# A change to a kernel

A Trainium2 kernel in raw Bass. Each change is traced through the code before it is run; then its result is given, and at the end why.

## The inputs

From the reference program:

~~~python
D_MODEL = 1024
BATCH = 1
SEQ = 256
DEPTH = 1
D_MIX = 1024
HG_HEADS = 4
HG_KDIM = 128
HG_VDIM = 128
HG_WIDTH = HG_HEADS * HG_VDIM
HG_CHUNK = 64
SW_HEADS = 4
SW_HDIM = 64
SW_WIDTH = SW_HEADS * SW_HDIM
SW_PATTERNS = ((128, 1), (512, 4), (2048, 16))
SW_BLOCK = 128
RK_HEADS = 4
RK_HDIM = 64
RK_WIDTH = RK_HEADS * RK_HDIM
RK_DECAY_LORA = 64
RK_AAA_LORA = 64
RK_MV_LORA = 32
RK_GATE_LORA = 128
RK_GN_EPS = 64e-5
HG_IN = 4 * HG_WIDTH
SW_IN = 3 * SW_WIDTH
RK_IN = 3 * RK_WIDTH + RK_DECAY_LORA + RK_AAA_LORA + RK_GATE_LORA
N_IN = HG_IN + SW_IN + RK_IN
D_FF = 2816
CONV_W = 3
PLE_DIM = 256
NORM_EPS = 1e-6
MEM_LEN = 256
EPS = 1e-6
NEG_INF = -1e30
CONV_WIDTH = 512
CONV_KERNEL = 31
NSA_HEADS = 8
HEAD_DIM = 64
NSA_WIDTH = NSA_HEADS * HEAD_DIM
NSA_KV_GROUPS = 2
HEADS_PER_GROUP = NSA_HEADS // NSA_KV_GROUPS
KV_WIDTH = NSA_KV_GROUPS * HEAD_DIM
MIX_WIDTH = CONV_WIDTH + NSA_WIDTH
ROT_DIM = HEAD_DIM // 4
ROPE_THETA = 500000.0
CMP_BLOCK = 32
CMP_STRIDE = 16
def setup_inputs(seed=0):
    out = dict(first_inputs(seed))
    for name, value in second_inputs(seed + 1).items():
        if name != "x":
            out[name + "_2"] = value
    return out
def setup_inputs(seed=0):
    import zlib
    import numpy as np
    out = dict(_drawn_inputs(seed))
    spreads = {}
    factors = {'norm_mix_g': 3.71,
     'norm_ffn_g': 4.109,
     'norm_ple_g': 8.0,
     'final_norm_g': 2.787,
     'hgrn_gnorm_g': 7.196,
     'rwkv_w2': 8.0,
     'rwkv_a0': 4.623,
     'rwkv_a2': 5.119,
     'rwkv_k_k': 6.656,
     'rwkv_k_a': 4.307,
     'rwkv_ln_w': 8.0,
     'rwkv_ln_b': 8.0,
     'ffn_conv_b': 4.439,
     'mix_norm_g_2': 5.917,
     'conv_dw_b_2': 3.35,
     'conv_ln_g_2': 6.249,
     'conv_ln_b_2': 7.512,
     'cmp_pos_2': 8.0,
     'cmp_b1_2': 8.0,
     'cmp_b2_2': 8.0,
     'mem_q_norm_g_2': 8.0,
     'mem_kv_norm_g_2': 8.0,
     'peer_norm_g_2': 8.0,
     'peer_w_q_2': 4.173,
     'peer_sub_keys_2': 4.145,
     'peer_u_2': 4.582,
     'peer_v_2': 4.157,
     'final_norm_g_2': 2.823}
    for name, (base, spread) in spreads.items():
        noise = np.random.default_rng([zlib.crc32(name.encode()), seed]).standard_normal(out[name].shape)
        drawn = base * np.exp(spread * noise) if base else spread * noise
        out[name] = jnp.asarray(drawn.astype(out[name].dtype))
    for name, factor in factors.items():
        out[name] = (out[name] * factor).astype(out[name].dtype)
    return out
~~~

## The kernel

This version passes the check below. Parts that the changes do not touch are left out, as marked.

~~~python
import concourse.bass as bass
import numpy as np
from concourse import mybir
from contextlib import ExitStack
F32 = mybir.dt.float32
F32R = mybir.dt.float32r
I32 = mybir.dt.int32
U32 = mybir.dt.uint32
ALU = mybir.AluOpType
ACT = mybir.ActivationFunctionType
AX = mybir.AxisListType
P = 128
T = 256
TT = T // P
D = 1024
KD = D // P
CW = 512
UNIT = 1024
UNITS = 4
EPS = 1e-6
NEG = -1e30
HG_H, HG_K, HG_C = 4, 128, 64
RK_H, RK_N, RK_C = 4, 64, 64
# ... lines 24 to 29 left out
CONV_K, CONV_T = 31, 4
CONV_PE = 20
NSA_H, NSA_G, NSA_D = 8, 2, 64
# ... lines 33 to 41 left out
EARLY = EARLY_SELECT + EARLY_GATES
# ... lines 43 to 50 left out
BY_HALVES = ((0, 0), (0, 1), (1, 0), (1, 1), (0, 2), (0, 3), (1, 2), (1, 3))
# ... lines 52 to 55 left out
STREAM = {}
# ... lines 57 to 60 left out
    STREAM[_name] = (_at, _count)
# ... lines 62 to 64 left out
    plan, at = {}, 0
# ... lines 66 to 80 left out
    first = []
    for level in range(LEVELS):
        b = 2 << level
        left, right = i % b < b // 2, i % b >= b // 2
# ... lines 85 to 108 left out
        self.sem, self.chained, self.n, self.steps, self.known = sem, chained, 0, [], {}
        self.strand, self.last = "main", {"main": 0}
    def now(self):
        return (self.sem, self.last[self.strand])
    def wait(self, *needs):
        for need in needs:
            if need is None or need[1] <= 0:
                continue
            sem, value = need
            if self.known.get(id(sem), 0) < value:
                self.known[id(sem)] = value
                self.steps.append(lambda e, sem=sem, value=value: e.wait_ge(sem, value))
    def do(self, f, *needs, own=None):
        self.wait(*needs)
        if self.chained if own is None else own:
            self.wait(self.now())
        self.n += 1
        self.last[self.strand] = self.n
        self.steps.append(lambda e: f(e).then_inc(self.sem, 1))
        return self.now()
    def quiet(self, f, *needs):
        self.wait(*needs)
        self.steps.append(f)
# ... lines 132 to 136 left out
        self.pairs, self.free, self.strand = pairs, [()] * (2 * len(pairs)), "main"
        self.turn = {"main": 0}
        self.range = {"main": (4, 4)}
    def take(self, n=1):
        lo, count = self.range[self.strand]
        turn = self.turn[self.strand]
        if n == 2 and turn % 2:
            turn += 1
        at = lo + turn % count
        self.turn[self.strand] = turn + n
        needs = [x for b in range(at, at + n) for x in self.free[b]]
        return at, self.pairs[at // 2][:, at % 2 * 512:(at % 2 + n) * 512], needs
    def release(self, at, n, *tokens):
        for b in range(at, at + n):
            self.free[b] = tokens
def build(nc, stream, cols, rows, consts0, consts1, consts2, x, mem, positions, small_w, cmp_w1, cmp_w2, peer_keys, p_t, out):
    ctx = ExitStack()
    with ctx:
        def sb(name, shape, dt=F32):
            return ctx.enter_context(nc.sbuf_tensor(name, shape, dt))
        def sem(name):
            return ctx.enter_context(nc.semaphore(name))
        raw = [sb(f"raw{i}", [P, UNIT]) for i in range(UNITS)]
        w_hi = [sb(f"w_hi{i}", [P, UNIT], F32R) for i in range(2)]
        w_lo = [sb(f"w_lo{i}", [P, UNIT], F32R) for i in range(2)]
        x_hi, x_lo = sb("x_hi", [P, KD, T], F32R), sb("x_lo", [P, KD, T], F32R)
# ... lines 163 to 171 left out
        ps_chunk = [ctx.enter_context(nc.psum_tensor(f"ps_chunk{i}", [P, 1024], F32)) for i in range(2)]
        ps_misc = ctx.enter_context(nc.psum_tensor("ps_misc", [P, 4, 512], F32))
        misc = ps_misc[:, :, :].rearrange("p b n -> p (b n)")
        banks = Banks([ps_chunk[0][:, :], ps_chunk[1][:, :], misc[:, 0:1024], misc[:, 1024:2048]])
        s_w = [sem(f"s_w{i}") for i in range(UNITS)]
        s_hi1, s_hi = sem("s_hi1"), sem("s_hi")
        s_lo1, s_lo = sem("s_lo1"), sem("s_lo")
        s_use1, s_use = sem("s_use1"), sem("s_use")
        s_ev = sem("s_ev")
# ... lines 181 to 187 left out
        def c(name, i=0, n=1):
            return col[:, COLS[name][0] + i:COLS[name][0] + i + n]
# ... lines 190 to 212 left out
        chunk_at = [0]
# ... lines 214 to 218 left out
        def mm(out, lhsT, rhs, start=True, stop=True):
            return lambda e: e.matmul(out, lhsT, rhs, start=start, stop=stop, skip_group_check=True)
# ... lines 221 to 293 left out
        def over_chunks(lane, first, count, body):
            def run(e):
# ... lines 296 to 299 left out
                pairs = (end - n) // 2
# ... lines 301 to 310 left out
        def split_hi(e, q, n, width=CW):
            e.wait_ge(s_w[q], n * 16 + 16)
            for part, used_up, made in ((0, s_use1, s_hi1), (1, s_use, s_hi)):
                if not isinstance(n, int) or UNITS * n + q >= 2:
                    e.wait_ge(used_up, n * UNITS + (q - 1))
                s = slice(part * CW, part * CW + width)
                e.activation(w_hi[q % 2][:, s], raw[q][:, s], ACT.Copy).then_inc(made, 1)
        def split_lo(e, q, n, parts=(0, 1), width=CW):
            for part, high, made in [((0, s_hi1, s_lo1), (1, s_hi, s_lo))[i] for i in parts]:
                e.wait_ge(high, n * UNITS + (q + 1))
                s = slice(part * CW, part * CW + width)
                e.tensor_tensor(w_lo[q % 2][:, s], raw[q][:, s], w_hi[q % 2][:, s].bitcast(F32),
                                ALU.subtract).then_inc(made, 1)
        halves_of_unit = ((0, s_lo1, s_use1), (1, s_lo, s_use))
        split_ahead = [1]
        def split_chunks(first, count, act_hooks=(), dve_hooks=(), more=0, ahead=2):
            begin = split_ahead[0]
            split_ahead[0] = ahead
            for lane, split, hooks in ((act, split_hi, act_hooks), (dve, split_lo, dve_hooks)):
# ... lines 330 to 340 left out
                def run(e, body=body, split=split, hooks=hooks):
                    body(e, first, 0, False, begin)
                    n, end = first + 1, first + count + min(more, 1)
                    pairs = (end - n) // 2
# ... lines 345 to 358 left out
                    else:
                        for hook in hooks:
                            if hook:
                                hook(e, (n - 1) % 2, n - 1)
                        for q in range(1, ahead):
                            split(e, q, n)
# ... lines 365 to 401 stand in the diff
                        last.then_inc(used_up, 1)
            over_chunks(pe, first, count, body)
            return first, count
        s_eva = sem("s_eva")
        out_of_dense, half_out_of_dense = [0], [0]
        def woven_split(u):
            if not split_up_to[0] == u < dense_end[0]:
                return
            split_up_to[0] += 1
            width = widths.get(u // UNITS, CW)
# ... lines 412 to 418 stand in the diff
            def run(e):
                e.wait_ge(made, u + 1)
                if token_major:
# ... lines 422 to 451 stand in the diff
                for b in ((0, 1) if token_major and q == UNITS - 1 else (q // 2,) if not token_major and q % 2 else ()):
                    def run(e, b=b):
                        e.wait_ge(s_use, u + 1)
                        s = slice(b * CW, b * CW + width)
                        e.activation(evac(n)[:, s], ps_chunk[n % pairs][:, s],
                                     func(n)).then_inc((s_eva, s_ev)[b], 1)
                    act.quiet(run)
                    if b == 0:
                        half_out_of_dense[0] = n + 1
# ... lines 461 to 467 stand in the diff
                        products(u, part, some)
                        if (part, some) == (0, 0):
                            woven_split(u + 1)
                        yield
                evacuate(u)
                if u % UNITS == UNITS - 1:
                    out_of_dense[0] = chunk_at[0] = u // UNITS + 1
        split_up_to, dense_end, dense_number = [0], [UNITS * STREAM["w_out"][0] + 1], {}
        def dense_again(first, end):
            split_up_to[0], dense_end[0] = UNITS * first + split_ahead[0], UNITS * end + 1
            split_ahead[0] = 1
            pool.wait((s_lo1, split_up_to[0]))
        def evacuated(n, *lanes):
# ... lines 481 to 483 left out
            for lane in lanes:
                lane.wait((s_ev, n))
        def half_evacuated(n, *lanes):
# ... lines 487 to 489 left out
            for lane in lanes:
                lane.wait((s_eva, dense_number[n - 1]))
        def copy_hook(first, dst):
            def hook(e, slot, m):
                e.wait_ge(s_use, m * UNITS + UNITS)
                at = m - first
                e.activation(dst(at) if isinstance(at, int) else dst(bass.ds(at, 1)), ps_chunk[slot][:, :],
                             ACT.Copy).then_inc(s_ev, 1)
# ... lines 498 to 500 left out
        PART, BIAS, ROOT, INV = 0, 4, 6, 8
        diagonal = picks[:, 0, :].rearrange("p (t n) -> p t n", t=TT)
        s_part, s_sum = sem("s_part"), sem("s_sum_h")
# ... lines 504 to 509 left out
        def inverse_root(squared, bias, *needs, scale=1.0 / D):
            made = []
            for t in range(TT):
                root = act.do(lambda e, t=t: e.activation(ss[:, ROOT + t:ROOT + t + 1], ss[:, 2 + t:3 + t], ACT.Sqrt,
                                                          scale=scale, bias=bias(t)), squared[t], *needs, own=False)
                dve.do(lambda e, t=t: e.reciprocal(ss[:, INV + t:INV + t + 1], ss[:, ROOT + t:ROOT + t + 1]), root)
                made.append(dve.do(lambda e, t=t: e.tensor_scalar(diagonal[:, t, :], ident, ss[:, INV + t:INV + t + 1],
                                                                  None, ALU.mult)))
            return made
        def keep_warm(n):
            at, ps, free = banks.take()
            pe.wait(*free)
            for _ in range(n):
# ... lines 523 to 538 stand in the diff
            for i, s in enumerate(srcs):
                done = pe.do(lambda e, i=i, s=s: e.transpose(ps[0:rows_out, i * P:(i + 1) * P], s, ident),
                             *needs, *free)
            tokens = evac(ps[0:rows_out, 0:len(srcs) * P], done)
# ... lines 543 to 563 stand in the diff
                if lane is act:
                    return (act.do(lambda e: e.activation(dst, ps, ACT.Copy), done),)
                return (dve.do(lambda e: e.tensor_copy(dst, ps), done),)
            return evac
        def softmax(products, heads, length, scale, add, mult, gate, weights, needs, stats):
# ... lines 569 to 583 left out
            if mult is None and length >= P:
                v = dve.do(lambda e: e.tensor_scalar(top, top, -1.0, None, ALU.mult))
                yield
                for hd in range(heads):
                    a = act.do(lambda e, hd=hd: e.activation(weights[:, hd, :], weights[:, hd, :], ACT.Exp,
                                                             bias=top[:, hd:hd + 1], accum_out=den[:, hd:hd + 1]),
                               v, own=False)
# ... lines 591 to 602 left out
            dve.do(lambda e: e.reciprocal(den, den))
            if gate is not None:
                dve.do(lambda e: e.tensor_tensor(den, den, gate, ALU.mult))
# ... lines 606 to 611 stand in the diff
                if m == first:
                    e.wait_ge(s_use, m * UNITS + UNITS)
                    e.tensor_tensor(h[:, :, 0:CW], h[:, :, 0:CW],
                                    ps_chunk[slot][:, :].rearrange("p (t n) -> p t n", t=TT), ALU.add).then_inc(s_ev, 1)
# ... lines 616 to 623 stand in the diff
                e.sem_inc(s_ev, 1)
            def first_squares(e, slot, m):
                if m == first:
                    e.wait_ge(s_ev, first + 1)
                    for t in range(TT):
                        e.activation(xn[:, t, 0:CW], h[:, t, 0:CW], ACT.Square,
                                     accum_out=ss[:, PART + t:PART + t + 1]).then_inc(s_part, 1)
                    e.activation(ss[:, 15:16], c("one"), ACT.Sqrt)
            split_chunks(first, count, act_hooks=(None, first_squares), dve_hooks=(add,))
# ... lines 633 to 638 stand in the diff
                e.wait_ge(s_use, first * UNITS + 6)
                e.tensor_tensor(h[:, :, 0:CW], h[:, :, 0:CW],
                                ps_chunk[first % 2][:, :].rearrange("p (t n) -> p t n", t=TT), ALU.add).then_inc(s_ev, 1)
            def first_squares(e):
                e.wait_ge(s_ev, first + 1)
                for t in range(TT):
                    e.activation(xn[:, t, 0:CW], h[:, t, 0:CW], ACT.Square,
                                 accum_out=ss[:, PART + t:PART + t + 1]).then_inc(s_part, 1)
                e.activation(ss[:, 15:16], c("one"), ACT.Sqrt)
# ... lines 648 to 655 stand in the diff
                e.sem_inc(s_ev, 1)
# ... lines 657 to 678 stand in the diff
        added_by = {}
        def half_of_x(src, half, t):
            def evac(ps, done):
                hi, lo = (a[:, 4 * half:4 * half + 4, t * P:(t + 1) * P] for a in (x_hi, x_lo))
                ps = ps.rearrange("p (k n) -> p k n", n=P)
                a = act.do(lambda e: e.activation(hi, ps, ACT.Copy), done, own=False)
                return (dve.do(lambda e: e.tensor_tensor(lo, ps, hi.bitcast(F32), ALU.subtract), a, own=False),)
            return turn([src[:, t, k * P:(k + 1) * P] for k in range(4)], [dve.now()], evac)
        def normed_x(gain, added, *bias_made, warm=12):
# ... lines 688 to 694 stand in the diff
        strict, inclusive, head_ones = masks[:, 7, :], masks[:, 8, :], masks[:, 9, :]
        restart = k1[:, 10 * P:10 * P + D]
        sw_held = k1[:, 10 * P + D:10 * P + D + 512].rearrange("p (t n) -> p t n", t=TT)
# ... lines 698 to 704 left out
        keep_warm(18)
        prepare_root()
        squared = [square(t, slice(0, D), 2 + t, have_x[t]) for t in range(TT)]
# ... lines 708 to 719 stand in the diff
        zi, zg = (Z[:, n, :].rearrange("p (t n) -> p t n", t=TT) for n in (5, 6))
        zv = Z[:, 7, :].rearrange("p (t n) -> p t n", t=TT)
        base = used[0]
        def hgrn():
            K, LF, B, KL = cut(D), cut(D), cut(D), cut(D)
# ... lines 725 to 742 left out
            for level in range(-1, LEVELS):
                if level < 0:
                    q_l, k_l, mask, v = zq, K, masks[:, 6, :], dve.now()
                else:
                    b = 2 << level
                    view = lambda a, b=b: a.rearrange("p (m b) -> p m b", b=b)
                    left = lambda a, b=b, view=view: view(a)[:, :, 0:b // 2]
# ... lines 750 to 776 left out
            last = view(B)[:, :, HG_C - 1:HG_C]
# ... lines 778 to 871 left out
        def rwkv():
# ... lines 873 to 876 left out
            U, RH = picks[:, 2, :], cut(T)
# ... lines 878 to 1109 left out
        def memory_tokens():
# ... lines 1111 to 1119 left out
            v = dve.do(lambda e: e.tensor_scalar(h[:, 0, :], h[:, 0, :], ss[:, 4:5], None, ALU.mult))
            a = act.do(lambda e: e.activation(h[:, 1, :], h[:, 1, :], ACT.Copy, scale=ss[:, 5:6]), a)
            yield
# ... lines 1123 to 1130 stand in the diff
        kv = nc.dram_tensor("memory_kv", [4, P, UNIT], F32, kind="Internal").ap()
        s_kv = [sem(f"s_kv{slot}") for slot in range(2)]
        tokens_turned, first_chunks_read = [], []
# ... lines 1134 to 1140 stand in the diff
            yield from dense(*STREAM["w_in token"], True, lambda n: Z[:, n, :])
            yield
            while not (tokens_turned and first_chunks_read):
                yield "early"
            k_first, v_first = STREAM["mem_k"][0], STREAM["mem_v"][0]
            for first, token_major in ((k_first, False), (v_first, True)):
                for n in (first, first + 1):
                    act.wait(*first_chunks_read, *[(s_kv[n % 2], 16)] * (n > k_first + 1))
                    yield from dense(n, 1, token_major, lambda n: Z[:, n % 2, :], *tokens_turned)
                    act.quiet(lambda e, n=n: e.dma_start(kv[n - k_first], Z[:, n % 2, :]).then_inc(s_kv[n % 2], 16),
# ... lines 1151 to 1154 left out
        weave(MIXERS_ORDER, dense=(0, 2, dense_chunks()), rwkv=(4, 4, rwkv()), hgrn=(2, 2, hgrn_and_windows()),
              memory=(0, 2, memory_tokens()))
        act.wait((s_kv[0], 32), (s_kv[1], 32))
        dve.wait((s_lo1, dense_end[0]))
        fence()
        x_again = load("x_again", h[:, :, :], x.rearrange("(t p) n -> p t n", p=P))
        plain = lambda k: c("one")
# ... lines 1162 to 1166 left out
        def ffn(added):
            phase("ffn", ("GT_hi", [P, NF, T], F32R), ("GT_lo", [P, NF, T], F32R), ("arena", [P, 8192], F32))
            GT_hi, GT_lo = places["GT_hi"], places["GT_lo"]
            UC = cut(2, 4, T)
# ... lines 1171 to 1174 left out
            s_tap, s_sum, s_gv, s_gt = (sem(n) for n in ("s_tap", "s_sum", "s_gv", "s_gt"))
            def newest_tap(e, slot, m):
                i = m - first
                e.wait_ge(s_use, m * UNITS + UNITS)
                if not isinstance(i, int) or i > 1:
                    e.wait_ge(s_gv, i - 1)
                for piece in range(4):
                    at = i * 16 + (tap0 + 4 * piece)
                    last = e.activation(UC[:, slot, piece, :], ps_chunk[slot][:, piece * T:(piece + 1) * T],
# ... lines 1184 to 1227 left out
            PL = cut(2 * T)
# ... lines 1229 to 1231 left out
            for k in range(2):
                piece = PL[:, k * T:(k + 1) * T]
# ... lines 1234 to 1239 left out
        def ffn_down(GT_hi, GT_lo, s_gl, first, count, into_p):
            pe.wait(into_p, *[x for b in range(4, 8) for x in banks.free[b]])
            places["ple"] = cut(2 * D)
            def rows_of(e, u, x, k, out, begin, end):
                for half, made, used_up in halves_of_unit:
                    e.wait_ge(made, UNITS * first + u + 1)
                    for t in range(TT):
                        last = product3(e, out(t, half), [a[:, k, t * P:(t + 1) * P] for a in x],
                                        [w[u % 2][:, half * CW:(half + 1) * CW] for w in (w_hi, w_lo)], begin, end)
                    last.then_inc(used_up, 1)
# ... lines 1250 to 1259 left out
            pe.wait((s_ev, first))
            pe.steps.append(down)
            act.wait((s_use, UNITS * first + 2))
# ... lines 1263 to 1266 left out
            def half_sum(t, half):
                cols = slice(half * CW, (half + 1) * CW)
                return dve.do(lambda e: e.tensor_tensor(h[:, t, cols], h[:, t, cols], ps_chunk[t][:, cols], ALU.add),
                              own=False)
            dve.wait((s_use1, UNITS * (first + count)))
            half_sums = [half_sum(t, 0) for t in range(TT)]
            squared = [square(t, slice(0, CW), PART + t, half_sums[t]) for t in range(TT)]
            dve.wait((s_use, UNITS * (first + count)))
            half_sums = [half_sum(t, 1) for t in range(TT)]
            dve.quiet(lambda e: e.sem_inc(s_ev, count), half_sums[-1])
            bias_made = dve.do(lambda e: e.tensor_scalar(ss[:, BIAS:BIAS + TT], ss[:, PART:PART + TT], 1.0 / D, EPS,
# ... lines 1278 to 1283 left out
        def ple_and_norm(added):
            ple = places["ple"].rearrange("p (t n) -> p t n", t=TT)
            gate = cut(TT, D)
# ... lines 1287 to 1301 stand in the diff
                e.sem_inc(s_ev, 1)
                e.activation(ss[:, 15:16], c("one"), ACT.Sqrt)
            def gated_sum(e, slot, m):
                at = m - first
                cols = halves[at]
                if at == 0:
                    e.wait_ge(s_ev, first + 1)
# ... lines 1309 to 1325 left out
            def first_squares(e, slot, m):
                if m == first:
                    cols = halves[0]
                    for src, made, at, over in ((h, s_ple_sum, PART, gate), (xn, s_gain, 10, ple)):
                        for t in range(TT):
                            e.wait_ge(made[t], 1)
                            e.activation(over[:, t, cols], src[:, t, cols], ACT.Square,
                                         accum_out=ss[:, at + t:at + t + 1]).then_inc(s_square, 1)
            s_ple, s_gate, s_square, s_bias = (sem(n) for n in ("s_ple", "s_gate", "s_square", "s_bias"))
            s_ple_sum, s_gain = ([sem(f"s_{n}{t}") for t in range(TT)] for n in ("ple_sum", "gain"))
            dve.wait(have_gain)
            split_chunks(first, count, act_hooks=(hook, first_squares), dve_hooks=(gated_sum,))
            squared = []
# ... lines 1339 to 1356 left out
        squared = ple_and_norm(added)
        def mixers_2():
# ... lines 1359 to 1372 left out
            x_parts, normed_ends = {}, []
# ... lines 1374 to 1393 left out
        def conv_module(Z2, first, x_parts):
            pad = CONV_K - 1
            U = cut(CONV_T, T + pad)
# ... lines 1397 to 1440 left out
            def taps_by_dve():
                for j in range(CONV_PE, CONV_K):
                    for k in range(CONV_T):
# ... lines 1444 to 1446 left out
                        tap, src = taps[:, k, j:j + 1], U[:, k, j:j + T]
# ... lines 1448 to 1461 left out
            def layer_norm(ready):
                YT, SQ = (xn[:, i, :].rearrange("p (t n) -> p t n", t=TT) for i in range(2))
# ... lines 1464 to 1480 left out
                SF = SQ.rearrange("p t n -> p (t n)")
                for b in range(2):
                    def evac(ps, done, b=b):
                        for i in range(2):
                            k = 2 * b + i
                            last = act.do(lambda e, k=k, i=i: e.activation(
                                SF[:, k * T:(k + 1) * T], ps[:, i * T:(i + 1) * T], ACT.Silu, scale=c("conv_ln_g_2", k),
# ... lines 1488 to 1494 stand in the diff
            return taps_by_pe(), taps_by_dve()
        def nsa(Z2, first, causal, seen, seen_add, inv, pos_raw, cmpw1, cmpw2, begin, x_parts):
# ... lines 1497 to 1517 left out
            made = {}
# ... lines 1519 to 1529 left out
            def rope(x, count, four):
# ... lines 1531 to 1533 left out
                dve.wait(made["angles"])
# ... lines 1535 to 1538 left out
            def queries():
# ... lines 1540 to 1544 left out
                two_pi, high = 2 * np.pi, 6.28125
# ... lines 1546 to 1587 left out
                    def evac(ps, done, m=m):
                        ps = ps.rearrange("p (m t) -> p m t", t=T)
                        act.do(lambda e: e.activation(XK[0:64, m:m + 2, :], ps[0:64, :, :], ACT.Copy), done)
                        return (act.do(lambda e: e.activation(XK[64:128, m:m + 2, 0:T - 1], ps[64:128, :, 1:T], ACT.Copy)),)
# ... lines 1592 to 1753 left out
        def peer_select(added, *ends):
# ... lines 1755 to 1764 left out
            AU, BASE = cut(2, T), cut(2, T)
# ... lines 1766 to 1865 left out
        early = nc.dram_tensor("early_rows", [EARLY, P, T], F32, kind="Internal").ap()
# ... lines 1867 to 1997 left out
        def peer_experts():
# ... lines 1999 to 2109 left out
            for half, done in ((0, s_use1), (1, s_use)):
                dve.wait((done, u0 + 2 * rest + 2))
                added = [dve.do(lambda e, t=t, half=half: e.tensor_tensor(
# ... lines 2113 to 2136 left out
        for lane in work:
# ... lines 2138 to 2174 left out
    parts = {}
# ... lines 2176 to 2187 left out
    for n, units in (("q", feature_units), ("k", feature_units), ("v", token_units), ("o", token_units)):
# ... lines 2189 to 2192 left out
    for name, (first, count) in STREAM.items():
# ... lines 2194 to 2205 left out
        at, n = COLS[name]
        cols[:, at:at + n] = value
    tiles = lambda v: v.reshape(-1, P).T
    for name, (at, n) in COLS.items():
# ... lines 2210 to 2221 left out
    for name, (at, n) in ROWS_1.items():
# ... lines 2223 to 2247 left out
~~~

## The check

Each version is built for the chip and then run in the instruction-level simulator with its race detector on. The run must end, and the outputs must be finite and agree with the reference within bounds. A version can fail by a data race, a semaphore race, a deadlock, NaN or inf, wrong values, a read of memory that it has not written, or a refusal by the build. The simulator fills memory that was never written with NaN and refuses most reads of bytes that still belong to an earlier tile. The race detector takes semaphore waits and drains, with what follows from them, as order. Queue order serves between TensorE's matmuls and transposes, except in the row-tile case below; on another engine it does not order a compute instruction's write after an earlier compute instruction's read, whatever the distance. It also counts as data races, when nothing orders them, two engines on one PSUM bank and 32-partition quadrant, reads included; two matmuls from different row tiles of one tiling mode into one bank and quadrant; and two Pool instructions in which different Q7 cores both read or both write the same 16 partitions, the cores being counted from each operand's start partition. A wait on an engine's compute instruction covers its earlier compute instructions. Most reads of SBUF or PSUM bytes last written under another tensor's name are refused, padding included.

## Change 1, to the kernel above

~~~diff
--- before.py
+++ after.py
@@ -365,37 +365,82 @@
                 lane.wait((s_ev, first))
                 lane.steps.append(run)
             chunk_at[0] = first + count
-        def product3(e, o, stationary, moving, start, stop):
-            for i, (a, b) in enumerate(((0, 0), (1, 0), (0, 1))):
+        def product3(e, o, stationary, moving, start, stop, low_x=None):
+            for i, (a, b) in enumerate(((0, 0), (1, 0), (0, 1)) if low_x is None else ((0, 0), (0, 1), (1, 0))):
+                if i == 2 and low_x is not None:
+                    e.wait_ge(*low_x)
                 last = e.matmul(o, stationary[a], moving[b], start=start and i == 0, stop=stop and i == 2,
+                                skip_group_check=True)
+            return last
+        def high_x(e, o, w, k, start):
+            for i, a in enumerate(w):
+                e.matmul(o, a[:, k * P:(k + 1) * P], x_hi[:, k, :], start=start and i == 0, stop=False,
+                         skip_group_check=True)
+        def low_x(e, o, w, tiles, made):
+            for k in tiles:
+                e.wait_ge(*made[k][1])
+                last = e.matmul(o, w[0][:, k * P:(k + 1) * P], x_lo[:, k, :], start=False, stop=k == KD - 1,
                                 skip_group_check=True)
             return last
         def room(e, n):
             if not isinstance(n, int) or n > 1:
                 e.wait_ge(s_ev, n - 1)
+        s_tile, tiles_made = sem("s_tile"), [0]
         def multiply(name, token_major, by_k=()):
             first, count = STREAM[name]
-            def made_x(e, n, k):
-                if isinstance(n, int) and n == first and by_k and k % 2 == 0:
-                    for sem, value in by_k[k // 2]:
-                        e.wait_ge(sem, value)
+            if token_major:
+                tiles_made[0] += 1
+            def first_two(e, slot, n):
+                units = [(ps_chunk[slot][:, q * T:(q + 1) * T], (w_hi[q], w_lo[q])) for q in range(2)]
+                for k in range(KD):
+                    e.wait_ge(*by_k[k][0])
+                    for q, (o, w) in enumerate(units):
+                        if k % 4 == 0:
+                            e.wait_ge(halves_of_unit[k // 4][1], n * UNITS + (q + 1))
+                        high_x(e, o, w, k, k == 0 and q == 0)
+                for o, w in units:
+                    for part, _, used_up in halves_of_unit:
+                        low_x(e, o, w, range(4 * part, 4 * part + 4), by_k).then_inc(used_up, 1)
+            def last_unit(e, slot, n):
+                q = UNITS - 1
+                w = (w_hi[q % 2], w_lo[q % 2])
+                for t in range(TT):
+                    for part, made, used_up in halves_of_unit:
+                        k = 2 * q + part
+                        if t == 0:
+                            e.wait_ge(made, n * UNITS + (q + 1))
+                        last = product3(e, ps_chunk[slot][:, t * CW:(t + 1) * CW],
+                                        [x[:, k, t * P:(t + 1) * P] for x in (x_hi, x_lo)],
+                                        [a[:, part * CW:(part + 1) * CW] for a in w], False, k == KD - 1)
+                        if t == TT - 1:
+                            last.then_inc(used_up, 1)
+                    if t == 0:
+                        last.then_inc(s_tile, 1)
             def body(e, slot, n, half):
                 room(e, n)
+                fresh = isinstance(n, int) and n == first and by_k
                 for q in range(UNITS):
+                    if fresh and not token_major and q < 2:
+                        if q == 0:
+                            first_two(e, slot, n)
+                        continue
+                    if token_major and n == first + count - 1 and q == UNITS - 1:
+                        last_unit(e, slot, n)
+                        continue
                     w = (w_hi[q % 2], w_lo[q % 2])
                     for part, made, used_up in halves_of_unit:
                         e.wait_ge(made, n * UNITS + (q + 1))
                         if token_major:
                             k = 2 * q + part
-                            made_x(e, n, k)
+                            if fresh:
+                                e.wait_ge(*by_k[k][0])
                             for t in range(TT):
                                 last = product3(e, ps_chunk[slot][:, t * CW:(t + 1) * CW],
                                                 [x[:, k, t * P:(t + 1) * P] for x in (x_hi, x_lo)],
-                                                [a[:, part * CW:(part + 1) * CW] for a in w], k == 0, k == KD - 1)
+                                                [a[:, part * CW:(part + 1) * CW] for a in w], k == 0, k == KD - 1,
+                                                by_k[k][1] if fresh else None)
                         else:
                             for k in range(4 * part, 4 * part + 4):
-                                if q == 0:
-                                    made_x(e, n, k)
                                 last = product3(e, ps_chunk[slot][:, q * T:(q + 1) * T],
                                                 [a[:, k * P:(k + 1) * P] for a in w],
                                                 [x[:, k, :] for x in (x_hi, x_lo)], k == 0, k == KD - 1)
@@ -412,7 +457,7 @@
             act.quiet(lambda e: split_hi(e, u % UNITS, u // UNITS, width))
             pool.quiet(lambda e: split_lo(e, u % UNITS, u // UNITS, (0,), width))
             dve.quiet(lambda e: split_lo(e, u % UNITS, u // UNITS, (1,), width))
-        def woven_products(u, n, q, part, some, token_major, ps, left, x_made):
+        def woven_products(u, n, q, part, some, token_major, ps, left, x_made=None, tile_end=False):
             width = widths.get(n, CW)
             w = (w_hi[u % 2], w_lo[u % 2])
             _, made, used_up = halves_of_unit[part]
@@ -422,30 +467,47 @@
                     if q == 0 and part == 0 and n:
                         e.wait_ge(*left[some])
                     k = 2 * q + part
-                    for need in x_made(k):
-                        e.wait_ge(*need)
+                    if x_made:
+                        e.wait_ge(*x_made[k][0])
                     last = product3(e, ps[:, some * CW:some * CW + width],
                                     [x[:, k, some * P:(some + 1) * P] for x in (x_hi, x_lo)],
-                                    [a[:, part * CW:part * CW + width] for a in w], k == 0, k == KD - 1)
+                                    [a[:, part * CW:part * CW + width] for a in w], k == 0, k == KD - 1,
+                                    x_made[k][1] if x_made else None)
                 else:
                     if q % 2 == 0 and part == 0 and some == 0 and n:
                         e.wait_ge(*left[q // 2])
                     for k in range(4 * part + 2 * some, 4 * part + 2 * some + 2):
-                        for need in x_made(k):
-                            e.wait_ge(*need)
                         last = product3(e, ps[:, q * T:(q + 1) * T],
                                         [a[:, k * P:(k + 1) * P] for a in w],
                                         [x[:, k, :] for x in (x_hi, x_lo)], k == 0, k == KD - 1)
                 if some:
                     last.then_inc(used_up, 1)
+                elif tile_end:
+                    last.then_inc(s_tile, 1)
             pe.quiet(run)
+        def woven_first_two(u, ps, left, by_k, i):
+            units = [(ps[:, q * T:(q + 1) * T], (w_hi[q], w_lo[q])) for q in range(2)]
+            def high(e):
+                if i == 0 and u:
+                    e.wait_ge(*left)
+                for k in (2 * i, 2 * i + 1):
+                    e.wait_ge(*by_k[k][0])
+                    for q, (o, w) in enumerate(units):
+                        if k % 4 == 0:
+                            e.wait_ge(halves_of_unit[k // 4][1], u + q + 1)
+                        high_x(e, o, w, k, k == 0 and q == 0)
+            def low(e):
+                o, w = units[i // 2 - 2]
+                part = i % 2
+                low_x(e, o, w, range(4 * part, 4 * part + 4), by_k).then_inc(halves_of_unit[part][2], 1)
+            pe.quiet(high if i < 4 else low)
         def dense(first, count, token_major, evac, *needs, by_k=(), pairs=1, func=lambda n: ACT.Copy):
+            def left_by(n):
+                return ((s_ev, n - 1),) * 2 if pairs == 2 else ((s_eva, dense_number[n - 1]) if n - 1 in dense_number else (s_ev, n), (s_ev, n))
             def products(u, part, some):
                 n, q = divmod(u, UNITS)
-                left = ((s_ev, n - 1),) * 2 if pairs == 2 else ((s_eva, dense_number[n - 1]) if n - 1 in dense_number else (s_ev, n), (s_ev, n))
-                fresh = by_k and (n == first if token_major else u == first * UNITS)
-                woven_products(u, n, q, part, some, token_major, ps_chunk[n % pairs], left,
-                               lambda k: by_k[k // 2] if fresh and k % 2 == 0 else ())
+                woven_products(u, n, q, part, some, token_major, ps_chunk[n % pairs], left_by(n),
+                               by_k if token_major and n == first else None)
             def evacuate(u):
                 n, q = divmod(u, UNITS)
                 width = widths.get(n, CW)
@@ -461,7 +523,18 @@
             pe.wait(*needs)
             for n in range(first, first + count):
                 dense_number[n] = len(dense_number) + 1
-            for u in range(first * UNITS, (first + count) * UNITS):
+            units = range(first * UNITS, (first + count) * UNITS)
+            if by_k and not token_major:
+                woven_split(units[0])
+                woven_split(units[1])
+                for i in range(8):
+                    woven_first_two(units[0], ps_chunk[first % pairs], left_by(first)[0], by_k, i)
+                    if i == 4:
+                        woven_split(units[2])
+                    yield
+                evacuate(units[1])
+                units = units[2:]
+            for u in units:
                 woven_split(u)
                 for part in range(2):
                     for some in range(2):
@@ -523,16 +596,20 @@
                 pe.quiet(mm(ps[:, 0:P], ident, ident))
             banks.release(at, 1)
         half_bias = lambda t: ss[:, BIAS + t:BIAS + t + 1]
-        def scaled_x(src, gain, diagonals, between=None):
+        def scaled_x(src, gain, diagonals):
+            taken = [banks.take() for _ in range(KD // 2)]
+            turned = [None] * len(taken)
+            for t in range(TT):
+                for b, (_, ps, free) in enumerate(taken):
+                    for i, k in enumerate((b, b + len(taken))):
+                        turned[b] = pe.do(mm(ps[:, (2 * i + t) * P:(2 * i + t + 1) * P], src[:, t, k * P:(k + 1) * P],
+                                             diagonal[:, t, :]), diagonals[t], *free)
             by_k = []
-            for b in range(KD // 2):
-                at, ps, free = banks.take()
-                for i, (k, t) in enumerate(((k, t) for k in (2 * b, 2 * b + 1) for t in range(TT))):
-                    done = pe.do(mm(ps[:, i * P:(i + 1) * P], src[:, t, k * P:(k + 1) * P], diagonal[:, t, :]),
-                                 diagonals[t], *free)
-                tokens = into_x(ps, 2 * b, gain, [done])
-                banks.release(at, 1, *tokens)
-                by_k.append(tokens)
+            for k in range(KD):
+                i, b = divmod(k, len(taken))
+                by_k += into_x(taken[b][1][:, i * T:(i + 1) * T], k, gain, [turned[b]] + [by_k[k - len(taken)][1] for _ in range(i)])
+            for b, (at, _, _) in enumerate(taken):
+                banks.release(at, 1, by_k[b + len(taken)][1])
             return by_k
         def turn(srcs, needs, evac, rows_out=P, banks_n=1):
             at, ps, free = banks.take(banks_n)
@@ -543,21 +620,20 @@
             banks.release(at, banks_n, *tokens)
             return tokens
         def into_x(src, k, gain, needs):
-            for i in range(src.shape[1] // T):
-                piece = src[:, i * T:(i + 1) * T]
-                act.do(lambda e, i=i, piece=piece: e.activation(x_hi[:, k + i, :], piece, ACT.Copy, scale=gain(k + i)),
-                       *needs, own=False)
-            for i in range(src.shape[1] // T):
-                piece = src[:, i * T:(i + 1) * T]
-                v = dve.do(lambda e, i=i, piece=piece: e.scalar_tensor_tensor(
-                    out=x_lo[:, k + i, :], in0=piece, scalar=gain(k + i), in1=x_hi[:, k + i, :].bitcast(F32),
-                    op0=ALU.mult, op1=ALU.subtract), act.now(), own=False)
-            return (v,)
+            pieces = [src[:, i * T:(i + 1) * T] for i in range(src.shape[1] // T)]
+            high = [act.do(lambda e, i=i, piece=piece: e.activation(x_hi[:, k + i, :], piece, ACT.Copy, scale=gain(k + i)),
+                           *needs, own=False) for i, piece in enumerate(pieces)]
+            return [(high[i], dve.do(lambda e, i=i, piece=piece: e.scalar_tensor_tensor(
+                out=x_lo[:, k + i, :], in0=piece, scalar=gain(k + i), in1=x_hi[:, k + i, :].bitcast(F32),
+                op0=ALU.mult, op1=ALU.subtract), high[-1], own=False)) for i, piece in enumerate(pieces)]
         def feature_major(src, gain, needs, k0=0, tiles=KD):
             by_k = []
             for b in range(tiles // 2):
                 pieces = [src[:, t, k * P:(k + 1) * P] for k in (2 * b, 2 * b + 1) for t in range(TT)]
-                by_k.append(turn(pieces, needs, lambda ps, done, b=b: into_x(ps, k0 + 2 * b, gain, [done])))
+                def evac(ps, done, b=b):
+                    by_k.extend(into_x(ps, k0 + 2 * b, gain, [done]))
+                    return (by_k[-1][1],)
+                turn(pieces, needs, evac)
             return by_k
         def copy_evac(lane, dst):
             def evac(ps, done):
@@ -606,6 +682,7 @@
             return dve.do(lambda e: e.tensor_tensor(weights, weights, wide(den), ALU.mult))
         def add_projection(name, by_k=()):
             first, count = multiply(name, True, by_k)
+            tile = tiles_made[0]
             parts, sums = parts_made[0], sums_made[0]
             parts_made[0], sums_made[0] = parts + TT, sums + TT
             def add(e, slot, m):
@@ -616,8 +693,8 @@
                     return
                 e.wait_ge(s_part, parts + TT)
                 e.tensor_scalar(ss[:, BIAS:BIAS + TT], ss[:, PART:PART + TT], 1.0 / D, EPS, ALU.mult, ALU.add)
-                e.wait_ge(s_use, m * UNITS + UNITS)
                 for t in range(TT):
+                    e.wait_ge(*((s_tile, tile), (s_use, m * UNITS + UNITS))[t])
                     e.tensor_tensor(h[:, t, CW:D], h[:, t, CW:D], ps_chunk[slot][:, t * CW:(t + 1) * CW],
                                     ALU.add).then_inc(s_sum, 1)
                 e.wait_ge(s_sum, sums + TT)
@@ -633,6 +710,8 @@
             return [(s_sum, sums + t + 1) for t in range(TT)]
         def woven_projection(name, x_parts, *needs):
             first, _ = STREAM[name]
+            tiles_made[0] += 1
+            tile = tiles_made[0]
             parts, sums = parts_made[0], sums_made[0]
             parts_made[0], sums_made[0] = parts + TT, sums + TT
             def first_half(e):
@@ -648,8 +727,8 @@
             def second_half(e):
                 e.wait_ge(s_part, parts + TT)
                 e.tensor_scalar(ss[:, BIAS:BIAS + TT], ss[:, PART:PART + TT], 1.0 / D, EPS, ALU.mult, ALU.add)
-                e.wait_ge(s_use, first * UNITS + 2 * UNITS)
                 for t in range(TT):
+                    e.wait_ge(*((s_tile, tile), (s_use, first * UNITS + 2 * UNITS))[t])
                     e.tensor_tensor(h[:, t, CW:D], h[:, t, CW:D], ps_chunk[(first + 1) % 2][:, t * CW:(t + 1) * CW],
                                     ALU.add).then_inc(s_sum, 1)
                 e.wait_ge(s_sum, sums + TT)
@@ -657,22 +736,23 @@
             for i, (chunk, q) in enumerate(BY_HALVES):
                 u, n = first * UNITS + i, first + chunk
                 woven_split(u)
-                for part in range(2):
-                    for some in range(2):
-                        if chunk == 0:
-                            yield
-                            while (q // 2, some) not in x_parts:
-                                yield "early"
-                            pe.wait(*x_parts[q // 2, some])
-                        woven_products(u, n, q, part, some, True, ps_chunk[n % 2], ((s_ev, n - 1),) * 2, lambda k: ())
-                        if (part, some) == (0, 0):
-                            woven_split(u + 1)
-                        if i == 6 and (part, some) == (0, 1):
-                            dve.wait(*needs)
-                            dve.quiet(first_half)
-                        if i == 6 and (part, some) == (1, 1):
-                            act.quiet(first_squares)
+                last = i == len(BY_HALVES) - 1
+                for part, some in ((0, 0), (1, 0), (0, 1), (1, 1)) if last else ((0, 0), (0, 1), (1, 0), (1, 1)):
+                    if chunk == 0:
                         yield
+                        while (q // 2, some) not in x_parts:
+                            yield "early"
+                        pe.wait(*x_parts[q // 2, some])
+                    woven_products(u, n, q, part, some, True, ps_chunk[n % 2], ((s_ev, n - 1),) * 2,
+                                   tile_end=last and part == 1)
+                    if (part, some) == (0, 0):
+                        woven_split(u + 1)
+                    if i == 6 and (part, some) == (0, 1):
+                        dve.wait(*needs)
+                        dve.quiet(first_half)
+                    if i == 6 and (part, some) == (1, 1):
+                        act.quiet(first_squares)
+                    yield
             dve.quiet(second_half)
             out_of_dense[0] = chunk_at[0] = first + 2
             added_by[name] = [(s_sum, sums + t + 1) for t in range(TT)]
@@ -688,7 +768,12 @@
             keep_warm(warm)
             dve.wait(*added)
             squared = [square(t, slice(CW, D), 2 + t, added[t]) for t in range(TT)]
-            return scaled_x(h, gain, inverse_root(squared, half_bias, *bias_made))
+            diagonals = inverse_root(squared, half_bias, *bias_made)
+            if split_ahead[0] == 1:
+                for lane, split in ((act, split_hi), (dve, split_lo)):
+                    lane.quiet(lambda e, split=split, n=chunk_at[0]: split(e, 1, n))
+                split_ahead[0] = 2
+            return scaled_x(h, gain, diagonals)
         Z = cut(8, 1024)
         k1 = cut(consts1.shape[1])
         masks = k1[:, 0:10 * P].rearrange("p (m n) -> p m n", m=10)
@@ -708,12 +793,13 @@
         diagonals = inverse_root(squared, lambda t: c("eps"))
         pe.wait(*have_x)
         for lane, parts in ((act, None), (pool, (0,)), (dve, (1,))):
-            lane.quiet((lambda e: split_hi(e, 0, 0)) if parts is None else (lambda e, parts=parts: split_lo(e, 0, 0, parts)))
-        split_up_to[0] = 1
+            for q in range(2):
+                lane.quiet((lambda e, q=q: split_hi(e, q, 0)) if parts is None else
+                           (lambda e, q=q, parts=parts: split_lo(e, q, 0, parts)))
+        split_up_to[0] = 2
         turned = scaled_x(h, lambda k: c("norm_mix_g", k), diagonals)
         have_tokens = load("memory", h[:, :, :], mem.rearrange("(t p) n -> p t n", p=P), pe.now())
         turned_last = turned[-1]
-        pe.wait(*turned[-1])
         zc = Z[:, 0:2, :].rearrange("p c (k t) -> p (c k) t", t=T)
         zq, zf = Z[:, 2, :], Z[:, 3, :]
         zb = Z[:, 4, :].rearrange("p (k t) -> p k t", t=T)
@@ -1123,8 +1209,8 @@
             yield from evacuated(8, pe, act, dve)
             for b in range(KD // 2):
                 pieces = [h[:, t, k * P:(k + 1) * P] for k in (2 * b, 2 * b + 1) for t in range(TT)]
-                tokens = turn(pieces, [v, a], lambda ps, done, b=b: into_x(
-                    ps, 2 * b, lambda k: c("mem_kv_norm_g_2", k), [done]))
+                tokens = turn(pieces, [v, a], lambda ps, done, b=b: (into_x(
+                    ps, 2 * b, lambda k: c("mem_kv_norm_g_2", k), [done])[-1][1],))
                 if b == KD // 2 - 1:
                     tokens_turned.extend(tokens)
                 yield
@@ -1134,7 +1220,7 @@
         def dense_chunks():
             later = {8: lambda: load("k1", lora, small_w), 12: lambda: load("k1", k1, consts1),
                      20: lambda: load("rows", row[:, :], rows[0:1, :].broadcast_to([P, D]))}
-            for i, _ in enumerate(dense(*STREAM["w_in feature"], False, lambda n: Z[:, n, :])):
+            for i, _ in enumerate(dense(*STREAM["w_in feature"], False, lambda n: Z[:, n, :], by_k=turned)):
                 if i in later:
                     loaded[i] = later[i]()
                 yield
@@ -1287,15 +1373,17 @@
             have_gain = load("gain", row[:, :], rows[1:2, :].broadcast_to([P, D]))
             t = normed_x(lambda k: c("norm_ple_g", k), added[:TT], *added[TT:], warm=20)
             first, count = multiply("ple_gate", True, t)
+            tile = tiles_made[0]
             halves = [slice(0, CW), slice(CW, D)]
             def hook(e, slot, m):
-                e.wait_ge(s_use, m * UNITS + UNITS)
                 at = m - first
                 if at == 0:
+                    e.wait_ge(s_use, m * UNITS + UNITS)
                     e.activation(gate[:, :, halves[0]], ps_chunk[slot][:, :].rearrange("p (t n) -> p t n", t=TT),
                                  ACT.Sigmoid).then_inc(s_ev, 1)
                     return
                 for t in range(TT):
+                    e.wait_ge(*((s_tile, tile), (s_use, m * UNITS + UNITS))[t])
                     e.activation(gate[:, t, halves[1]], ps_chunk[slot][:, t * CW:(t + 1) * CW],
                                  ACT.Sigmoid).then_inc(s_gate, 1)
                 e.wait_ge(s_gate, TT)
@@ -1488,7 +1576,7 @@
                                 bias=c("conv_ln_b_2", k)), done, own=False)
                         return (last,)
                     turn([YT[:, t, k * P:(k + 1) * P] for k in (2 * b, 2 * b + 1) for t in range(TT)], [v], evac)
-                made_x = into_x(SF, 0, plain, [act.now()])
+                made_x = (into_x(SF, 0, plain, [act.now()])[-1][1],)
                 for t in range(TT):
                     x_parts[0, t] = made_x
                 yield
~~~

### Trace

1. Hunks in order.
   - `product3` gains `low_x`. New `high_x`/`low_x`, semaphore `s_tile` and counter `tiles_made`. `multiply` gains `first_two` (units 0 and 1, bank 0 of `ps_chunk[slot]`) and `last_unit` (tile 0, then tile 1).
   - `woven_products` takes a list `x_made` and a flag `tile_end`. New `woven_first_two`; `dense` uses it.
   - `scaled_x` holds four banks, and `into_x` returns (high, low) token pairs per k. `feature_major`, the memory turn and the conv tail adapt.
   - `add_projection`, `woven_projection` and the PLE `hook` wait on `s_tile` for tile 0.
   - `normed_x` may split unit 1 early. The prologue splits units 0 and 1, and `pe.wait(*turned[-1])` goes.

2. Accumulation in `first_two`. Units 0 and 1 occupy columns 0:256 and 256:512 of one 2 KiB bank and are open together. Does unit 1's start destroy unit 0's sum? `high_x(e, o, w, k, k == 0 and q == 0)` with `start=start and i == 0` gives one start, on unit 0, k=0, `w_hi`. The Trainium skill's PSUM page states that `first_mm` clears the bits of the whole bank and that a later matmul finding a clear bit overwrites. So unit 1's first matmul overwrites its own columns and both then add. Middle trip k=4: two more adds each, after `halves_of_unit[1][1]`. `low_x` then adds `w_hi` times `x_lo` for k=0..7. The three products per k are all present. Unit 2 starts in the other bank, so the groups hold.

3. Operand readiness in those units. `by_k[k][0]` is the ACT token of x_hi and `made[k][1]` the DVE token of x_lo. Each `high_x` pair follows the first, and each `low_x` matmul follows the second. In the token-major form with `low_x` given, `product3` runs (0,0),(0,1),(1,0). Its stationary operand is x, so only index 2 reads x_lo, and `if i == 2 and low_x is not None` waits before it. Later units read x after PE has passed all eight pairs. The removed `pe.wait(*turned[-1])` is thereby replaced in `dense_chunks` by `by_k=turned`.

4. Can two units awaiting splits deadlock? Unit u's split waits `used_up` at u-1. For chunk n, unit 1 needs 4n, that is, every earlier chunk finished, so units 0 and 1 can both sit in the two weight buffers. Unit 2 needs `s_use1` at 4n+1, and PE signals that at low step i=4 without needing unit 2. In `dense`, step i=4 is queued on PE before `woven_split(units[2])`. Unit 3 needs 4n+2, supplied by i=6. Unit 1's `s_use` comes at i=7, and `evacuate(units[1])` waits u+1 on it. No cycle appears.

5. Prologue counters. ACT runs `split_hi(e, q, 0)` for q=0,1; `UNITS * n + q >= 2` is false, so only `s_w[q]` gates them. Pool makes part 0 and DVE part 1, two increments each of `s_lo1` and `s_lo`. `split_up_to[0] = 2` makes `woven_split(0)` and `woven_split(1)` return at once. Yields remain 8 for the first two units, so indices 8, 12 and 20 of `later` keep their places.

6. `scaled_x` banks. The main range `(4, 4)` makes four takes the distinct banks 4..7. Bank b holds k=b and k=b+4, at columns (2i+t)·128, and these matmuls do not accumulate across instructions. `turned[b]` is the last matmul on bank b, so ACT reads after PE finishes there. Could ACT reading k=4 in bank 4 meet DVE reading k=0 in that bank? The needs include `by_k[k - len(taken)][1]`, the DVE token of k=0. DVE on k=4 then waits `high[-1]`. Release carries `by_k[b + len(taken)][1]`, the last reader. Other pairs use other banks. The collision question closes.

7. `into_x` with two pieces (`feature_major`, memory turn): both highs precede any low, because every low waits `high[-1]`. The last low token therefore covers all readers of the bank, and `return (by_k[-1][1],)` is a proper token tuple. The conv call passes four pieces of `SF` and unwraps the same way. In the other calls, rewriting x_hi is protected since its needs include a PE token issued after PE's earlier uses of x.

8. `s_tile` in `last_unit`. Units 0 to 2 started both tiles, so start False at k=6,7 is right. Tile 0 does parts 0 and 1, then `last.then_inc(s_tile, 1)`; tile 1 does both and increments `s_use1`, `s_use`. The stages t=0 and t=1 lie in different banks (512 columns each), so DVE or ACT reading tile 0 while PE writes tile 1 does not collide. Weight buffers are released only after tile 1. Does skipping `by_k` for k=6,7 matter? The printed token-major users handle two chunks (`if m == first` and a second), so the last chunk is not fresh; PE has already passed all eight waits.

9. The comparison `n == first + count - 1` lacks an `isinstance` guard. With two chunks, `pairs = (end - n) // 2` is 0 in the visible splitting arithmetic, and feature-major calls stop at `token_major and`. `over_chunks` itself is partly left out.

10. `s_tile` numbering. Each token-major `multiply` and each `woven_projection` raises `tiles_made` once, and PE increments once. All increments come from PE in queue order, so a wait for `tile` can be met only by that increment. In the woven order (0,0),(1,0),(0,1),(1,1), `tile_end=last and part == 1` fires at (1,0) through the `elif`; some=1 releases the weights. The dense path never increments `s_tile`.

11. PLE `hook`: at 0 still waits `s_use`; at 1 waits `s_tile` for t=0 and 4m+4 for t=1, then `s_gate` for both before the increment of `s_ev`. The chunk buffer is not given back early.

12. `normed_x` early split. `chunk_at[0]` is the next chunk after `split_chunks` (`first + count`) or after the woven projection (`first + 2`). `split_ahead[0] = 2` makes the next `begin` 2, or `dense_again` start at 4·first+2 with Pool waiting for that count, so unit 1 is not split twice. w_hi is guarded by `used_up`; w_lo follows `high`.

13. One question: after a woven projection Pool makes the `s_lo1` increment for the next unit 0, and DVE now makes the next one sooner. If DVE were not behind Pool, a wait could be met by either. The first weave is followed by `dve.wait((s_lo1, dense_end[0]))`. The line after the second weave is left out, so this stays a residual doubt, as do hidden callers of `into_x`, `scaled_x` or `feature_major`. The printed callers were all adapted.

14. Weighing. No printed line yields a fault. The riskiest new access is the pair of interleaved sums in one PSUM bank, closed by `k == 0 and q == 0`. Next is ACT and DVE sharing a bank in `scaled_x`, closed by `by_k[k - len(taken)][1]`. The remaining risk is the ordering of Pool's and DVE's `s_lo1` increments in hidden lines. The forecast is a pass.

Verdict before the run: it passes the check (chance of passing: 80 in 100).

### Result

The version failed with a semaphore race.

~~~text
SemaphoreRace: DVE (I-8071) increments semaphore 106:s_lo1 from 161 to 162 and is not ordered after SP (I-68)'s wait for it >= 161, which can be met by Pool (I-11961) (incremented it to 161) and also by this update: on hardware the wait may pass after either.
~~~

## Trying a fix

Step 13 found this. With `chunk_at[0]` at 40, Pool makes `s_lo1` 161 and the early split in `normed_x` makes DVE's 162, ordered after neither Pool's increment nor SP's wait for 161. DVE must first wait for unit 160's count.

~~~diff
--- before.py
+++ after.py
@@ -771,4 +771,5 @@
             diagonals = inverse_root(squared, half_bias, *bias_made)
             if split_ahead[0] == 1:
+                dve.wait((s_lo1, UNITS * chunk_at[0] + 1))
                 for lane, split in ((act, split_hi), (dve, split_lo)):
                     lane.quiet(lambda e, split=split, n=chunk_at[0]: split(e, 1, n))
~~~

DVE waits for `s_lo1` at 161 before its increment to 162, so that increment follows every increment SP's wait counted and the race closes. After a plain chunk DVE has likely made the count itself. Pool's split of unit 160 needs nothing from DVE's early split, so no cycle appears. The remaining risk is a left-out place with a stale `chunk_at[0]`, or another fault hidden behind this one. Chance of passing: 84 in 100.

The patched version passed the check.

The pass confirms that the added wait puts DVE's increment behind Pool's; the patched version was not run on a chip. It cures the fault and keeps the early split. DVE's queue gives up some freedom: it now stands behind Pool's low split. The forecast's guess about a plain chunk rests on left-out lines. No run tested the other hunks alone. The opposite handover is already guarded by `pool.wait((s_lo1, split_up_to[0]))`.

## Why change 1 failed

An increment that a `>=` wait does not count, but by which the wait can also be met, must be ordered after that wait or after the increments that the wait counted. The message reports a breach of this rule. Before the change, `normed_x` made no early split.

A chip could be harmed (not run): PE's wait for unit 160 could pass before Pool has written the first half of `w_lo[0]`. SP's wait likely guards a reload of `raw`.

The trace in hindsight. Step 13 left the order of Pool and DVE to a line that is not printed, although the printed lines showed that the block in `normed_x` supplies none: the waits inside `split_hi` and `split_lo` name only `s_w`, `s_use1`, `s_use`, `s_hi1` and `s_hi`. `dve.wait(*added)` leads to PE's use of the projection's own units, not to Pool's split of the next one.

Step 12 closed the same block by checking double splitting and buffer reuse, without asking which engine made the previous `s_lo1` increment. Step 10 asked exactly that question for `s_tile` alone. The printed `dve.wait((s_lo1, dense_end[0]))` after the first weave showed such a handover guarded by an explicit wait. Step 14 named this risk last, behind two PSUM accesses that were already closed, and should have ranked it first. Its sentence "No printed line yields a fault" was false: the early split in `normed_x` is printed and makes the increment that races.

To carry over. When a change moves an increment of a counting semaphore earlier, and another engine makes the preceding increment, check that the moved one is ordered after the increments that a wait for a lower count relies on, or after that wait itself; waits on its data inputs alone need not give either order.
